# A change to a kernel

A Trainium2 kernel in raw Bass. Each change is traced through the code before it is run; then its result is given, and at the end why.

## The inputs

From the reference program:

~~~python
D_MODEL = 1024
BATCH = 1
SEQ = 512
DEPTH = 2
DEC_BATCH = 8
DEC_SEQ = 1
PAST_LEN = 4096
PAGE_SIZE = 128
R_HEADS = 4
R_DK = 128
R_DV = 128
G_HEADS = 4
G_EXP = 128
G_DV = 128
M_INNER = 2 * D_MODEL
M_HEADS = 4
M_DH = M_INNER // M_HEADS
M_CONV = 4
QKV_BLOCK = 4
D_FF = 2816
CHUNK = 64
EPS = 1e-6
ROPE_BASE = 10000.0
N_EVEN = (DEPTH + 1) // 2
N_ODD = DEPTH // 2
EVEN_IN = 2 * R_HEADS * (R_DK + R_DV) + 2 * G_HEADS * (G_EXP + G_DV)
EVEN_OUT = R_HEADS * R_DV + G_HEADS * G_DV
kernel_name = 'hybrid_retention_hgrn2_mlstm_macaron_step'
~~~

The reference program's inputs, by name, type and shape:

~~~text
x_prompt: float32 [1, 512, 1024]
x_sample: float32 [8, 1, 1024]
state_ret: float32 [8, 1, 4, 128, 128]
state_hgrn: float32 [8, 1, 4, 128, 128]
state_mlstm_C: float32 [8, 1, 4, 512, 512]
state_mlstm_n: float32 [8, 1, 4, 512]
state_mlstm_m: float32 [8, 1, 4]
state_mlstm_conv: float32 [8, 1, 3, 2048]
norm_g: float32 [2, 3, 1024]
final_norm_g: float32 [1024]
ffn_w_gate: float32 [2, 2, 1024, 2816]
ffn_w_up: float32 [2, 2, 1024, 2816]
ffn_w_down: float32 [2, 2, 2816, 1024]
ev_w_in: float32 [1, 1024, 4096]
ev_w_out: float32 [1, 1024, 1024]
ret_norm_g: float32 [1, 4, 128]
hg_norm_g: float32 [1, 4, 128]
hg_lb_logits: float32 [3, 512]
ml_w_in: float32 [1, 1024, 4096]
ml_conv_w: float32 [1, 4, 2048]
ml_conv_b: float32 [1, 2048]
ml_w_q: float32 [1, 512, 4, 4]
ml_w_k: float32 [1, 512, 4, 4]
ml_w_v: float32 [1, 512, 4, 4]
ml_w_ig: float32 [1, 6144, 4]
ml_b_ig: float32 [1, 4]
ml_w_fg: float32 [1, 6144, 4]
ml_b_fg: float32 [1, 4]
ml_norm_g: float32 [1, 4, 512]
ml_skip: float32 [1, 2048]
ml_w_down: float32 [1, 2048, 1024]
~~~

## The kernel

This version passes the check below. Parts that the changes do not touch are left out, as marked.

~~~python
import math
from contextlib import ExitStack
import numpy as np
import concourse.bass as bass
from concourse import mybir
F32 = mybir.dt.float32
F32R = mybir.dt.float32r
U32 = mybir.dt.uint32
ALU = mybir.AluOpType
ACT = mybir.ActivationFunctionType
AX = mybir.AxisListType
P = 128
DM = 1024
KD = DM // P
TP = 512
NS = 8
T = TP + NS
HT = T // 2
NC = TP // P
# ... lines 20 to 22 left out
NH = 4
MI = 2048
KM = MI // P
DH = MI // NH
PAST = 4096
EPS = 1e-6
# ... lines 29 to 32 left out
V_CW, V_CB, V_MG, V_SK = 0, 64, 80, 96
V2_ROWS = 112
C_ID, C_CAUS, C_BD, C_SEL, C_EYE = 0, 128, 256, 288, 800
C_PERS = C_EYE + NS * NS
# ... lines 37 to 42 left out
def shape_tables():
    pers = np.zeros((P, C_PERS), np.float32)
# ... lines 45 to 73 left out
def hybrid_trunk(nc, a, o):
    ctx = ExitStack()
    with ctx:
        sems = {}
        def S(name):
            if name not in sems:
                sems[name] = ctx.enter_context(nc.semaphore("s_" + name))
            return sems[name]
# ... lines 82 to 86 left out
        def place(name, shape, dt=F32, at=None):
            size = (int(np.prod(shape[1:])) * 4 + 31) // 32 * 32
            offset = cur[0] if at is None else at
            if at is None:
                cur[0] += size
            assert offset + size <= avail, (name, offset + size, avail)
            return nc.alloc_sbuf_tensor_at("m_" + name, list(shape), dt, offset=base + offset)
        x = place("x", [P, KD, T])
        pers = place("pers", [P, C_PERS])
        vec1 = place("vec1", [P, V1_ROWS])
        vec2 = place("vec2", [P, V2_ROWS])
        ones = place("ones", [P, P])
        lbv = place("lbv", [P, 8, NH])
        acc = place("acc", [P, T])
        rstd = place("rstd", [P, T])
        tmp = [place(f"tmp{i}", [P, T]) for i in range(4)]
# ... lines 103 to 144 left out
        xm = place("xm", [P, KM, T])
        xc = place("xc", [P, KM, T])
        zz = place("zz", [P, KM, T])
# ... lines 148 to 151 left out
        c_stage = place("c_stage", [NS * 3, MI], at=tail)
        gwr = place("gwr", [P, 2, 3, KM, 4, 4], at=h_end)
        gwp = place("gwp", [P, KM, 4, 4], at=h_end + 6144)
        assert h_end + 6144 + 1024 <= h_at + 3 * KM * T * 4
        y_hi = place("y_hi", [P, KM, T], F32R, at=h_at)
        y_lo = place("y_lo", [P, KM, T], F32R, at=h_at + KM * T * 4)
        n_row = place("n_row", [NH, 2, TP])
        n_tok = place("n_tok", [NS * NH, DH])
# ... lines 160 to 173 stand in the diff
        k_tok = place("k_tok", [P, NC, DH])
        m_vtok = place("m_vtok", [P, NC, DH])
        assert cur[0] <= n_end
        cur[0] = w_at
        CR = 8
# ... lines 179 to 193 stand in the diff
            return ps[:, 2 * i:2 * i + 2, 0:HT]
        def two(ap):
            return ap.rearrange("p (a b) -> p a b", a=2)
        ident = pers[:, C_ID:C_ID + P]
# ... lines 198 to 208 left out
        def _(sp):
            sp.dma_start(pers[:, :], a["c_pers"]).then_inc(S("ld_pers"), 16)
# ... lines 211 to 219 left out
            for r0, src, i in rows:
                sp.dma_start(v_stage[r0:r0 + src.shape[0], i, :], src).then_inc(S("ld_vec"), 16)
            for c in range(NC):
                sp.dma_start(x_tok[:, c, :], a["x_prompt"][0, c * P:(c + 1) * P, :]).then_inc(S("ld_x"), 16)
            sp.dma_start(x_tok[0:NS, NC, :], a["x_sample"][:, 0, :]).then_inc(S("ld_x"), 16)
            def load(u, slot, src, kt, first=False):
                if not first:
                    sp.wait_ge(S("w_lo"), u - 1)
# ... lines 228 to 251 left out
            sp.wait_ge(S("w_mm"), first_unit["out_e"])
            for r, name in enumerate(("state_ret", "state_hgrn")):
                if r:
                    sp.wait_ge(S("st_sent"), 16)
                sp.dma_start(st_in[:, :, :], a[name].rearrange("b n h k v -> k (b n h) v")).then_inc(S("ld_st"), 16)
            sp.wait_ge(S("st_sent"), 32)
# ... lines 258 to 261 left out
            sp.wait_ge(S("w_mm"), first_unit["out_o"])
            sp.wait_ge(S("conv_sent"), 16 * 3)
# ... lines 264 to 266 left out
            for n in range(NH * NS * 4 + CR):
                if n >= CR:
                    sp.wait_ge(S("c_new"), n - CR + 1)
                    sp.dma_start(o["C_s"][memory(n - CR)], c_ring[:, n % CR, :]).then_inc(S(f"c_slot{n % CR}"), 16)
                m = n - 2
                if n < CR:
                    m = n
                elif n < CR + 2 or m >= NH * NS * 4:
                    continue
                if m >= CR:
                    sp.wait_ge(S(f"c_slot{m % CR}"), 32 * (m // CR))
                    sp.wait_ge(S("c_q"), m - CR + 1)
# ... lines 279 to 285 stand in the diff
        @block.gpsimd
        def _(pool):
            nc.gpsimd.memset(ones[:, :], 1.0).then_inc(S("ones"), 1)
            pool.wait_ge(S("x_add"), 2 * KD)
            pool.dma_start(tab[:, :], a["c_even"]).then_inc(S("ld_tab"), 16)
            for h in range(2 * NH):
                pool.wait_ge(S("st_out"), h + 1)
                pool.dma_start(o[("ret_p", "hgrn_p")[h // NH]][0, 0, h % NH], st_out[:, h, :]).then_inc(S("st_p_sent"), 16)
            for r, name in enumerate(("ret_s", "hgrn_s")):
                pool.wait_ge(S("st_new"), NS * NH * (r + 1))
                pool.wait_ge(S("st_q"), r + 1)
                pool.dma_start(o[name].rearrange("b n h k v -> k (b n h) v"), st_in[:, :, :]).then_inc(S("st_sent"), 16)
# ... lines 298 to 312 left out
            pool.dma_start(o["conv_s"][:, 0, 0:2, :], a["state_mlstm_conv"][:, 0, 1:3, :]).then_inc(S("conv_sent"), 16)
            pool.wait_ge(S("conv_o"), 4)
            pool.dma_start(o["conv_p"][0, 0], conv_o[0:3, :]).then_inc(S("conv_sent"), 16)
            pool.dma_start(o["conv_s"][:, 0, 2, :], conv_o[3:11, :]).then_inc(S("conv_sent"), 16)
            with nc.allow_non_contiguous_dma(reason="a few numbers"):
# ... lines 318 to 327 stand in the diff
            for c in range(5):
                rows = P if c < NC else NS
                dst = o["y_prompt"][0, c * P:(c + 1) * P, :] if c < NC else o["y_sample"][:, 0, :]
                pool.wait_ge(S("y_out"), 2 * (c + 1))
                pool.dma_start(dst, y_tok[0:rows, c, :]).then_inc(S("sent"), 16)
            for name, n in (("sent", 9), ("st_p_sent", 8), ("st_sent", 2), ("conv_sent", 3), ("cp_sent", 16)):
                pool.wait_ge(S(name), 16 * n)
        @block.scalar
        def _(act):
            done = [0]
            def link(ins):
                done[0] += 1
                ins.then_inc(S("act_own"), 1)
                act.wait_ge(S("act_own"), done[0])
            def hi(u, j, kt, first=False):
# ... lines 343 to 345 left out
                nc.scalar.activation(w_hi[:, j % 2, 0:kt * P], w_raw[:, j % 2, 0:kt * P], ACT.Copy).then_inc(S("w_hi"), 1)
            def norm(s, last=False):
                act.wait_ge(S("var"), s + 1)
                nc.scalar.activation(rstd[:, :], rstd[:, :], ACT.Sqrt).then_inc(S("std"), 1)
                for k in range(KD):
                    if not last:
                        act.wait_ge(S("xn_f"), KD * s + k + 1)
                        nc.scalar.activation(n_hi[:, k, :], tmp[k % 2][:, :], ACT.Copy).then_inc(S("xn_hi"), 1)
            def square(xs, d, dd):
                act.wait_ge(S("x_add"), KD * xs + d + 1)
                act.wait_ge(S("ones"), 1)
                nc.scalar.activation(tmp[2 + dd][:, :], x[:, bass.ds(d, 1), :].rearrange("p a t -> p (a t)"), ACT.Square)\
                    .then_inc(S("x_sq"), 1)
            def up(n):
                u0, f0 = first_unit[f"up{n}"], KF * n
                def body(i, last=False, first=False):
                    for c in range(2):
                        hi(u0 + 4 * i + 2 * c + 1, 2 * c + 1, KD, first and c == 0)
                        act.wait_ge(S("w_mm"), u0 + 4 * i + 2 * c + 1)
                        nc.scalar.activation(two(tmp[c][:, :]), pair(2 * c), ACT.Silu).then_inc(S("silu"), 1)
                        hi(u0 + 4 * i + 2 * c + 2, (2 * c + 2) % 4, KU if last and c == 1 else KD)
                        act.wait_ge(S("h_f"), f0 + 2 * i + c + 1)
                        act.wait_ge(S("ones"), 1)
                        nc.scalar.activation(h_hi[:, bass.ds(2 * i + c, 1), :].rearrange("p a t -> p (a t)"), tmp[2 + c][:, :],
                                             ACT.Copy).then_inc(S("h_hi"), 1)
# ... lines 371 to 397 left out
            for u in range(32):
# ... lines 399 to 403 left out
                if g < 2:
                    if u >= 2:
                        act.wait_ge(S("e_rot"), u - 1)
                    dst = (rq, rk)[g]
# ... lines 408 to 414 left out
                else:
                    dst, func = {2: (rv, ACT.Copy), 3: (rg, ACT.Silu), 4: (gq, ACT.Silu), 6: (gi, ACT.Copy),
# ... lines 417 to 455 left out
            for t in range(2 * NH + 2):
# ... lines 457 to 463 left out
                if 1 <= t <= 2 * NH:
                    act.wait_ge(S("hn_v"), t)
                    nc.scalar.activation(tmp[2 + (t - 1) % 2][:, :], tmp[2 + (t - 1) % 2][:, :], ACT.Sqrt).then_inc(S("hn_sd"), 1)
                if t >= 2:
                    act.wait_ge(S("hn_y"), t - 1)
                    nc.scalar.activation(n_hi[:, t - 2, :], (rv, gi)[(t - 2) // NH][:, (t - 2) % NH, :], ACT.Copy).then_inc(S("hn_hi"), 1)
# ... lines 470 to 479 left out
            nc.scalar.activation(cbuf[:, :, :], ps[:, 7, 0:KM * NS * 3].rearrange("p (k c) -> p k c", k=KM), ACT.Copy).then_inc(S("cbuf"), 1)
            u0 = first_unit["in_o"]
            for u in range(32):
                if u < 31:
                    hi(u0 + u + 1, (u + 1) % 4, KD)
                if 1 <= u <= KM:
                    act.wait_ge(S("o_cv"), u)
                    nc.scalar.activation(xc[:, u - 1, :], tmp[(u - 1) % 2][:, :], ACT.Silu).then_inc(S("o_xc"), 1)
                act.wait_ge(S("w_mm"), u0 + u + 1)
                if u < KM:
                    nc.scalar.activation(two(xm[:, u, :]), pair(u % 4), ACT.Copy).then_inc(S("o_ev"), 1)
                else:
                    nc.scalar.activation(two(zz[:, u - KM, :]), pair(u % 4), ACT.Silu).then_inc(S("o_z"), 1)
            act.wait_ge(S("gt_f"), 1)
            link(nc.scalar.activation(gx4, lf4, ACT.Abs))
            link(nc.scalar.activation(gx4, gx4, ACT.Exp, scale=-1.0))
            nc.scalar.activation(gx4, gx4, ACT.Ln, bias=1.0).then_inc(S("gt_l"), 1)
            act.wait_ge(S("gt_m"), 1)
            nc.scalar.activation(n_row[:, 1, :], n_row[:, 1, :], ACT.Exp).then_inc(S("gt_e"), 1)
# ... lines 499 to 505 stand in the diff
            for i in range(4):
# ... lines 507 to 520 stand in the diff
                act.wait_ge(S("o_wc"), h + 1)
                for c in range(NC):
                    act.wait_ge(S("o_tok"), 5 * h + c + 1)
# ... lines 524 to 530 stand in the diff
                    last = nc.scalar.activation(m_e[:, 0:P], m_d, ACT.Exp, bias=gc[:, c, h:h + 1])
# ... lines 532 to 561 stand in the diff
            hi(first_unit["out_o"], 0, KM // 2)
            down("out_o", KM // 2, 2, KD)
            norm(5)
# ... lines 565 to 574 left out
        def _(dve):
            done = [0]
            v = nc.vector
            def link(ins):
                done[0] += 1
                ins.then_inc(S("dve_own"), 1)
                dve.wait_ge(S("dve_own"), done[0])
            def lo(u, j, kt):
                dve.wait_ge(S("w_hi"), u + 1)
                v.tensor_tensor(w_lo[:, j % 2, 0:kt * P], w_raw[:, j % 2, 0:kt * P],
                                w_hi[:, j % 2, 0:kt * P].bitcast(F32), ALU.subtract).then_inc(S("w_lo"), 1)
            def acc_clear(xs):
                if xs:
                    dve.wait_ge(S("ssq"), xs)
                v.memset(acc[:, :], 0.0).then_inc(S("x_acc"), 1)
            def acc_add(xs, d, dd):
                dve.wait_ge(S("x_sq"), KD * xs + d + 1)
                dve.wait_ge(S("x_acc"), (KD + 1) * xs + d + 1)
                v.tensor_tensor(acc[:, :], acc[:, :], tmp[2 + dd][:, :], ALU.add).then_inc(S("x_acc"), 1)
            def norm(s, last=False):
                dve.wait_ge(S("ssq"), s + 1)
                v.tensor_scalar(two(rstd[:, :]), pair(3), 1.0 / DM, EPS, ALU.mult, ALU.add).then_inc(S("var"), 1)
# ... lines 597 to 677 left out
            for u in range(32):
# ... lines 679 to 681 left out
                if g < 2:
                    dve.wait_ge(S("e_sw"), u + 1)
                    dst, s = (rq, rk)[g][:, h, :], (1.0, float(P) ** -0.5)[g]
# ... lines 685 to 693 left out
            for h in range(NH):
# ... lines 695 to 697 left out
                at = 0
# ... lines 699 to 707 left out
            for h in range(NH):
# ... lines 709 to 755 left out
                for c in range(1, NC):
                    dst = e_s[:, c, :] if c < NC - 1 else st_out[:, NH + h, :]
# ... lines 758 to 823 left out
            for u in range(32):
# ... lines 825 to 841 left out
                if u == KM + 2:
                    dve.wait_ge(S("gt_mm"), 1)
                    v.tensor_copy(two(g8), pair(3)[0:NS]).then_inc(S("gt_g8"), 1)
                    dve.wait_ge(S("gt_fg"), 1)
                    dve.wait_ge(S("ld_b4"), 48)
                    v.tensor_scalar(two(lf4), pair(3)[0:NH], b4[:, 1:2], None, ALU.add).then_inc(S("gt_f"), 1)
# ... lines 848 to 851 left out
            link(v.tensor_tensor_scan(bb, ones[0:NH, 0:1].to_broadcast([NH, TP]), lf4[:, 0:TP], 0.0, ALU.mult, ALU.add))
            link(v.tensor_tensor(gg4, gg4, bb, ALU.subtract))
            link(v.tensor_tensor_scan(n_row[:, 0, :], gg4, gg4, 0.0, ALU.max, ALU.max))
            v.tensor_tensor(b4[:, 2:3], bb[:, TP - 1:TP], n_row[:, 0, TP - 1:TP], ALU.add)
            link(v.scalar_tensor_tensor(n_row[:, 1, :], bb, -1.0, n_row[:, 0, :], ALU.mult, ALU.subtract))
            link(v.tensor_scalar(n_row[:, 0, :], n_row[:, 0, :], -1.0, None, ALU.mult))
            link(v.tensor_tensor(m4[:, 5, :], lf4[:, TP:T], m4[:, 0, :], ALU.add))
            link(v.tensor_tensor(m4[:, 1, :], m4[:, 5, :], gi4[:, TP:T], ALU.max))
            link(v.tensor_tensor(m4[:, 2, :], m4[:, 5, :], m4[:, 1, :], ALU.subtract))
# ... lines 861 to 888 stand in the diff
                    dve.wait_ge(S("o_e"), NC * h + c + 1)
                    dve.wait_ge(S("o_s"), NC * h + c + 1)
                    v.tensor_tensor(m_p[:, at:at + n], ps[:, 4 + c % 2, 0:n], m_e[:, 0:n], ALU.mult).then_inc(S("o_p"), 1)
                    at += n
# ... lines 893 to 944 stand in the diff
            up(3)
            down("dn3", KU, 2, None, 0.5)
            norm(6, True)
        @block.tensor
        def _(pe):
            mm = nc.tensor.matmul
# ... lines 951 to 961 left out
            def norm(s):
                pe.wait_ge(S("ones"), 1)
# ... lines 964 to 1000 left out
            for h in range(NH):
# ... lines 1002 to 1014 left out
                at = 0
# ... lines 1016 to 1103 left out
            pe.wait_ge(S("o_xc"), KM)
# ... lines 1105 to 1121 left out
            pe.wait_ge(S("o_z"), KM)
# ... lines 1123 to 1129 left out
            nc.tensor.transpose(ps[0:NS, 2, 0:NH], m4[:, 3, :], ident[0:NH, 0:NH])
            sel = lambda h: pers[0:NH, C_SEL + h * P:C_SEL + (h + 1) * P]
            for h in range(NH):
                last = mm(ps[:, 3, h * 3 * NS:(h + 1) * 3 * NS], sel(h), m4[:, 2:5, :].rearrange("p r b -> p (r b)"), start=True, stop=True)
            last.then_inc(S("gt_c"), 1)
            for i in range(4):
                for j in range(4):
                    last = nc.tensor.transpose(ps[0:11, 4 + i, j * P:(j + 1) * P], xm[:, 4 * i + j, TP - 3:T], ident)
# ... lines 1138 to 1155 stand in the diff
                    cols = slice(c * P, (c + 1) * P) if c < NC else slice(TP, T)
                    m = P if c < NC else NS
                    if c == NC:
                        pe.wait_ge(S("o_tke"), 5 * h + c)
                    for j in range(4):
                        js = slice(j * P, (j + 1) * P)
                        if c < NC:
# ... lines 1163 to 1233 stand in the diff
            down("dn3", KU, 2, h_hi, h_lo, "h_lo", 3 * KF)
            norm(6)
            pe.wait_ge(S("xn_f"), KD * 7)
            for c in range(5):
# ... lines 1238 to 1263 left out
~~~

## The check

Each version is built for the chip and then run in the instruction-level simulator with its race detector on. The run must end, and the outputs must be finite and agree with the reference within bounds. A version can fail by a data race, a semaphore race, a deadlock, NaN or inf, wrong values, a read of memory that it has not written, or a refusal by the build. The simulator fills memory that was never written with NaN and refuses most reads of bytes that still belong to an earlier tile. The race detector takes semaphore waits and drains, with what follows from them, as order. Queue order serves between TensorE's matmuls and transposes, except in the row-tile case below; on another engine it does not order a compute instruction's write after an earlier compute instruction's read, whatever the distance. It also counts as data races, when nothing orders them, two engines on one PSUM bank and 32-partition quadrant, reads included; two matmuls from different row tiles of one tiling mode into one bank and quadrant; and two Pool instructions in which different Q7 cores both read or both write the same 16 partitions, the cores being counted from each operand's start partition. A wait on an engine's compute instruction covers its earlier compute instructions. Most reads of SBUF or PSUM bytes last written under another tensor's name are refused, padding included.

## Change 1, to the kernel above

~~~diff
--- before.py
+++ after.py
@@ -160,14 +160,15 @@
         gc = place("gc", [P, NC, NH])
         wcol = place("wcol", [P, NC])
         ab = place("ab", [P, NH, 3, NS])
-        ws8 = place("ws8", [NS, NH])
+        ws8 = place("ws8", [64, NH])
         m4 = place("m4", [NH, 6, NS])
         b4 = place("b4", [NH, 4])
         nt = place("nt", [P, 4, NS * NH])
         npo = place("npo", [P, NH * 4])
         npt = place("npt", [NH * 4, P])
         pn = place("pn", [P, 4, NS])
-        rd8 = place("rd8", [P, NS])
+        rd8 = place("rd8", [P, NH, NS])
+        mks = place("mks", [P, 2, 4, NS])
         cur[0] = n_at
         mq = place("mq", [P, 4, T])
         mk = place("mk", [P, 4, T])
@@ -179,15 +180,16 @@
         c_ring = place("c_ring", [P, CR, DH])
         bd = place("bd", [P, 3, 4, P])
         m_p = place("m_p", [P, 1280])
-        st_c = place("st_c", [P, DH])
-        v8 = place("v8", [NS, DH])
-        h8 = place("h8", [NS, DH])
+        st_c = place("st_c", [P, 2, DH])
+        r8 = place("r8", [P, DH])
+        v8 = [r8[32 * i:32 * i + NS, :] for i in range(2)]
+        h8 = r8[64:64 + NS, :]
         assert cur[0] <= w_end
         conv_o = place("conv_o", [11, MI], at=w_at)
         g8, gi4, lf4, gx4 = tmp[0][0:NS, :], tmp[1][0:NH, :], tmp[2][0:NH, :], tmp[3][0:NH, :]
         m_e, negm_b, gu_b = tmp[1][:, 0:TP], tmp[2][:, 0:TP], tmp[3][:, 0:TP]
         qm = acc[:, 0:4 * NS * NS].rearrange("p (k b c) -> p k b c", k=4, b=NS)
-        selw = acc[0:NS, 256:256 + P]
+        selw = [acc[32 * i:32 * i + NS, 256:256 + P] for i in range(2)]
         m_d = acc[:, 384:384 + P]
         ps = ctx.enter_context(nc.psum_tensor("ps", [P, 8, 512], F32))
         def pair(i):
@@ -279,7 +281,7 @@
                 sp.dma_start(c_ring[:, m % CR, :], a["state_mlstm_C"][memory(m)]).then_inc(S(f"c_slot{m % CR}"), 16)
             for i in range(CR):
                 sp.wait_ge(S(f"c_slot{i}"), 32 * (NH * NS * 4 // CR))
-            sp.wait_ge(S("o_yl"), KM)
+            sp.wait_ge(S("o_yl"), KM + 1)
             sp.wait_ge(S("cp_sent"), 16 * KM)
             down("out_o", a["ml_w_down"][0], KM // 2)
             ffn(3)
@@ -318,10 +320,12 @@
                 pool.wait_ge(S("m_out"), 1)
                 pool.dma_start(o["m_p"].rearrange("b n h -> (n h) b"), b4[:, 2:3]).then_inc(S("sent"), 16)
                 pool.dma_start(o["m_s"].rearrange("b n h -> (n h) b"), m4[:, 1, :]).then_inc(S("sent"), 16)
-            for h in range(NH):
-                for k in range(4):
-                    pool.wait_ge(S("c_out"), 4 * h + k + 1)
-                    pool.dma_start(o["C_p"][0, 0, h, k * P:(k + 1) * P, :], st_c[:, :]).then_inc(S("cp_sent"), 16)
+            pool.wait_ge(S("gt_cc"), 1)
+            for n in range(NH * NS * 4):
+                h, b = n // (4 * NS), n // 4 % NS
+                pool.wait_ge(S(f"c_slot{n % CR}"), 32 * (n // CR) + 16)
+                nc.gpsimd.tensor_scalar(c_ring[:, n % CR, :], c_ring[:, n % CR, :], ab[:, h, 0, b:b + 1], None, ALU.mult)\
+                    .then_inc(S("c_dec"), 1)
             pool.wait_ge(S("n_out"), 2)
             pool.dma_start(o["n_p"].rearrange("b n h (k p) -> (b n h k) p", p=P), npt[:, :]).then_inc(S("sent"), 16)
             pool.dma_start(o["n_s"].rearrange("b n h k -> (b n h) k"), n_tok[:, :]).then_inc(S("sent"), 16)
@@ -499,7 +503,8 @@
             nc.scalar.activation(m4[:, 2:5, :], m4[:, 2:5, :], ACT.Exp).then_inc(S("gt_e"), 1)
             act.wait_ge(S("gt_c"), 1)
             nc.scalar.activation(gc[:, :, :], ps[:, 1, 0:NC * NH].rearrange("p (c h) -> p c h", c=NC), ACT.Copy)
-            nc.scalar.activation(ws8[:, :], ps[0:NS, 2, 0:NH], ACT.Copy)
+            for i in range(2):
+                nc.scalar.activation(ws8[32 * i:32 * i + NS, :], ps[0:NS, 2, 0:NH], ACT.Copy)
             nc.scalar.activation(ab[:, :, :, :], ps[:, 3, 0:NH * 3 * NS].rearrange("p (h r b) -> p h r b", h=NH, r=3), ACT.Copy)
             nc.scalar.activation(nt[:, :, :], ps[:, 0, 0:P].rearrange("p (k n) -> p k n", k=4), ACT.Copy).then_inc(S("gt_cc"), 1)
             act.wait_ge(S("gt_cc"), 1)
@@ -507,14 +512,36 @@
                 act.wait_ge(S("conv_tr"), i + 1)
                 nc.scalar.activation(conv_o[:, i * 512:(i + 1) * 512], ps[0:11, 4 + i, :], ACT.Copy).then_inc(S("conv_o"), 1)
             KS = DH ** -0.5
+            def y_high(k):
+                act.wait_ge(S("o_y"), k + 1)
+                if k < KM:
+                    nc.scalar.activation(y_hi[:, k, 0:TP], tmp[2 + k % 2][:, 0:TP], ACT.Copy).then_inc(S("o_yh"), 1)
+                else:
+                    nc.scalar.activation(y_hi[:, :, TP:T], tmp[2][:, 0:KM * NS].rearrange("p (k b) -> p k b", k=KM), ACT.Copy)\
+                        .then_inc(S("o_yh"), 1)
+            def sample_rows(h):
+                act.wait_ge(S("c_q"), NS * 4 * (h + 1))
+                nc.scalar.activation(h8, ps[0:NS, 7, :], ACT.Copy).then_inc(S("o_h8e"), 1)
+            def new_state(h, k):
+                n = 4 * h + k
+                act.wait_ge(S("o_c"), n + 1)
+                if n >= 2:
+                    act.wait_ge(S("cp_sent"), 16 * (n - 1))
+                nc.scalar.activation(st_c[:, n % 2, :], ps[:, k % 2, :], ACT.Copy).then_inc(S("c_out"), 1)
+                act.wait_ge(S("c_out"), n + 1)
+                act.dma_start(o["C_p"][0, 0, h, k * P:(k + 1) * P, :], st_c[:, n % 2, :]).then_inc(S("cp_sent"), 16)
             for h in range(NH):
                 for t in range(8):
                     act.wait_ge(S("o_qk"), 8 * h + t + 1)
                     dst = (mq, mk)[t % 2]
-                    nc.scalar.activation(two(dst[:, t // 2, :]), pair(t % 4), ACT.Copy, scale=(1.0, KS)[t % 2]).then_inc(S("o_qke"), 1)
+                    nc.scalar.activation(two(dst[:, t // 2, :]), pair(t % 3), ACT.Copy, scale=(1.0, KS)[t % 2]).then_inc(S("o_qke"), 1)
+                    if h and t in (1, 2, 5, 7):
+                        y_high(4 * (h - 1) + (1, 2, 5, 7).index(t))
                 act.wait_ge(S("o_row"), h + 1)
-                nc.scalar.activation(negm_b, ps[:, 6, :], ACT.Copy).then_inc(S("o_nm"), 1)
-                nc.scalar.activation(gu_b, ps[:, 7, :], ACT.Copy)
+                if h:
+                    act.wait_ge(S("o_yl"), 4 * h)
+                nc.scalar.activation(negm_b, ps[:, 4, :], ACT.Copy).then_inc(S("o_nm"), 1)
+                nc.scalar.activation(gu_b, ps[:, 5, :], ACT.Copy)
                 act.wait_ge(S("o_nm"), h + 1)
                 link(nc.scalar.activation(wcol[:, :], gc[:, :, h], ACT.Exp, bias=negm_b[:, TP - 1:TP]))
                 nc.scalar.activation(wcol[:, :], wcol[:, :], ACT.Copy, scale=KS).then_inc(S("o_wc"), 1)
@@ -524,7 +551,9 @@
                     nc.scalar.activation(k_tok[:, c, :], ps[:, 2 * (c % 2), :], ACT.Copy, scale=wcol[:, c:c + 1])
                     nc.scalar.activation(m_vtok[:, c, :], ps[:, 2 * (c % 2) + 1, :], ACT.Copy).then_inc(S("o_tke"), 1)
                 act.wait_ge(S("o_tok"), 5 * h + 5)
-                nc.scalar.activation(v8[:, :], ps[0:NS, 1, :], ACT.Copy).then_inc(S("o_tke"), 1)
+                nc.scalar.activation(v8[h % 2], ps[0:NS, 1, :], ACT.Copy).then_inc(S("o_tke"), 1)
+                if h:
+                    sample_rows(h - 1)
                 for c in range(NC):
                     n = TP - c * P
                     act.wait_ge(S("o_dm"), NC * h + c + 1)
@@ -532,30 +561,28 @@
                     if n > P:
                         last = nc.scalar.activation(m_e[:, P:n], negm_b[:, (c + 1) * P:TP], ACT.Exp, bias=gc[:, c, h:h + 1])
                     last.then_inc(S("o_e"), 1)
-                for k in range(4):
-                    act.wait_ge(S("o_c"), 4 * h + k + 1)
-                    if 4 * h + k:
-                        act.wait_ge(S("cp_sent"), 16 * (4 * h + k))
-                    nc.scalar.activation(st_c[:, :], ps[:, k % 2, :], ACT.Copy).then_inc(S("c_out"), 1)
-                act.wait_ge(S("o_n"), h + 1)
-                nc.scalar.activation(npo[:, 4 * h:4 * h + 4], ps[:, 2, 0:4], ACT.Copy).then_inc(S("o_ne"), 1)
-                for n in range(h * NS * 4, (h + 1) * NS * 4):
-                    b = n // 4 % NS
-                    act.wait_ge(S(f"c_slot{n % CR}"), 32 * (n // CR) + 16)
-                    nc.scalar.activation(c_ring[:, n % CR, :], c_ring[:, n % CR, :], ACT.Copy, scale=ab[:, h, 0, b:b + 1])\
-                        .then_inc(S("c_dec"), 1)
-                act.wait_ge(S("c_q"), NS * 4 * (h + 1))
-                nc.scalar.activation(h8[:, :], ps[0:NS, 7, :], ACT.Copy).then_inc(S("o_h8e"), 1)
                 for j in range(4):
+                    if j == 2:
+                        new_state(h, 0)
+                        new_state(h, 1)
                     act.wait_ge(S("o_cen"), 4 * h + j + 1)
                     if j >= 2:
                         act.wait_ge(S("o_ss"), 4 * h + j - 1)
-                    nc.scalar.activation(tmp[j % 2][:, :], xm[:, 4 * h + j, :], ACT.Square).then_inc(S("o_sq"), 1)
+                    nc.scalar.activation(tmp[j % 2][:, 0:TP], xm[:, 4 * h + j, 0:TP], ACT.Square).then_inc(S("o_sq"), 1)
+                act.wait_ge(S("o_n"), h + 1)
+                nc.scalar.activation(npo[:, 4 * h:4 * h + 4], ps[:, 2, 0:4], ACT.Copy).then_inc(S("o_ne"), 1)
                 act.wait_ge(S("o_v"), h + 1)
-                nc.scalar.activation(rstd[:, :], rstd[:, :], ACT.Sqrt).then_inc(S("o_sd"), 1)
-                for j in range(4):
-                    act.wait_ge(S("o_y"), 4 * h + j + 1)
-                    nc.scalar.activation(y_hi[:, 4 * h + j, :], tmp[2 + j % 2][:, :], ACT.Copy).then_inc(S("o_yh"), 1)
+                nc.scalar.activation(rstd[:, 0:TP], rstd[:, 0:TP], ACT.Sqrt).then_inc(S("o_sd"), 1)
+                new_state(h, 2)
+                new_state(h, 3)
+            for j in range(4):
+                y_high(KM - 4 + j)
+            sample_rows(NH - 1)
+            act.wait_ge(S("o_cen"), 4 * NH + 1)
+            nc.scalar.activation(tmp[0][:, 0:KM * NS].rearrange("p (k b) -> p k b", k=KM), xm[:, :, TP:T], ACT.Square).then_inc(S("o_sq"), 1)
+            act.wait_ge(S("o_v"), NH + 1)
+            nc.scalar.activation(rstd[:, 0:NH * NS], rstd[:, 0:NH * NS], ACT.Sqrt).then_inc(S("o_sd"), 1)
+            y_high(KM)
             act.wait_ge(S("n_tr"), 1)
             nc.scalar.activation(npt[:, :], ps[0:NH * 4, 0, 0:P], ACT.Copy).then_inc(S("n_out"), 1)
             nc.scalar.activation(n_tok[:, :], ps[0:NS * NH, 1, :], ACT.Copy).then_inc(S("n_out"), 1)
@@ -861,28 +888,74 @@
             v.tensor_tensor(m4[:, 3, :], gi4[:, TP:T], m4[:, 1, :], ALU.subtract).then_inc(S("m_out"), 1)
             v.tensor_scalar(m4[:, 4, :], m4[:, 1, :], -1.0, None, ALU.mult).then_inc(S("gt_m"), 1)
             dve.wait_ge(S("gt_cc"), 1)
-            for h in range(NH):
+            def block_diag(h):
+                if h:
+                    dve.wait_ge(S("o_tok"), 5 * h)
                 for i in range(3):
                     ins = v.tensor_tensor(bd[:, i, :, :].rearrange("p k (n o) -> p k n o", o=4),
                                           w4[:, i, 4 * h:4 * h + 4, :].rearrange("p k (a o) -> p k a o", a=1).to_broadcast([P, 4, 32, 4]),
                                           pers[:, C_BD:C_BD + 32].rearrange("p (a n b) -> p a n b", a=1, b=1).to_broadcast([P, 4, 32, 4]),
                                           ALU.mult)
                 ins.then_inc(S("o_bd"), 1)
-                dve.wait_ge(S("o_qke"), 8 * (h + 1))
+            def spread_weights(h, b):
+                r = 32 * (h % 2)
+                v.tensor_scalar(selw[h % 2], ident[r:r + NS, r + b:r + b + 1].to_broadcast([NS, P]), ws8[r:r + NS, h:h + 1],
+                                None, ALU.mult).then_inc(S("o_sw"), 1)
+            def samples(h, b):
+                dve.wait_ge(S("o_vb"), NS * h + b + 1)
+                if b + 1 < NS:
+                    spread_weights(h, b + 1)
+                for k in range(4):
+                    n = (h * NS + b) * 4 + k
+                    dve.wait_ge(S("c_dec"), n + 1)
+                    v.scalar_tensor_tensor(c_ring[:, n % CR, :], ps[:, 6, :], mks[:, h % 2, k, b:b + 1],
+                                           c_ring[:, n % CR, :], ALU.mult, ALU.add).then_inc(S("c_new"), 1)
+            def output(k):
+                t = tmp[2 + k % 2][:, 0:TP]
+                if k % 4 >= 2:
+                    dve.wait_ge(S("o_yl"), k - 1)
+                link(v.scalar_tensor_tensor(t, xm[:, k, 0:TP], vec2[:, V_MG + k:V_MG + k + 1], rstd[:, 0:TP], ALU.mult, ALU.mult))
+                link(v.scalar_tensor_tensor(t, xc[:, k, 0:TP], vec2[:, V_SK + k:V_SK + k + 1], t, ALU.mult, ALU.add))
+                v.tensor_tensor(t, t, zz[:, k, 0:TP], ALU.mult).then_inc(S("o_y"), 1)
+                dve.wait_ge(S("o_yh"), k + 1)
+                v.tensor_tensor(y_lo[:, k, 0:TP], t, y_hi[:, k, 0:TP].bitcast(F32), ALU.subtract).then_inc(S("o_yl"), 1)
+            block_diag(0)
+            for h in range(NH + 1):
+                if h:
+                    dve.wait_ge(S("o_sd"), h)
+                    link(v.reciprocal(rstd[:, 0:TP], rstd[:, 0:TP]))
+                    output(4 * h - 4)
+                    output(4 * h - 3)
+                    samples(h - 1, 6)
+                    output(4 * h - 2)
+                    output(4 * h - 1)
+                if h < NH:
+                    dve.wait_ge(S("o_qke"), 8 * (h + 1))
+                    nh = nt[:, :, :].rearrange("p k (b h) -> p k b h", h=NH)[:, :, :, h]
+                    w3 = lambda r: ab[:, h, r:r + 1, :].to_broadcast([P, 4, NS])
+                    v.tensor_copy(mks[:, h % 2], mk[:, :, TP:T])
+                    link(v.tensor_tensor(pn[:, :, :], mk[:, :, TP:T], w3(1), ALU.mult))
+                    link(v.tensor_tensor(nh, nh, w3(0), ALU.mult))
+                    link(v.tensor_tensor(nh, nh, pn[:, :, :], ALU.add))
+                    v.tensor_tensor(pn[:, :, :], mq[:, :, TP:T], nh, ALU.mult).then_inc(S("o_pn"), 1)
+                    def diagonal(c):
+                        v.tensor_tensor(m_d, negm_b[:, c * P:(c + 1) * P], pers[:, C_CAUS:C_CAUS + P], ALU.add).then_inc(S("o_dm"), 1)
+                    dve.wait_ge(S("o_nm"), h + 1)
+                    diagonal(0)
+                if h:
+                    samples(h - 1, 7)
+                    dve.wait_ge(S("o_h8t"), h)
+                    v.tensor_tensor(xm[:, 4 * h - 4:4 * h, TP:T], ps[:, 6, 0:4 * NS].rearrange("p (k b) -> p k b", k=4),
+                                    rd8[:, h - 1:h, :].to_broadcast([P, 4, NS]), ALU.mult).then_inc(S("o_hs"), 1)
+                if h == NH:
+                    break
+                if h:
+                    dve.wait_ge(S("c_q"), NS * 4 * h)
                 for k in range(4):
                     ins = v.tensor_tensor(qm[:, k], mq[:, k:k + 1, TP:T].to_broadcast([P, NS, NS]),
                                           pers[:, C_EYE:C_EYE + NS * NS].rearrange("p (b c) -> p b c", b=NS), ALU.mult)
                 ins.then_inc(S("o_qm"), 1)
-                nh = nt[:, :, :].rearrange("p k (b h) -> p k b h", h=NH)[:, :, :, h]
-                w3 = lambda r: ab[:, h, r:r + 1, :].to_broadcast([P, 4, NS])
-                link(v.tensor_tensor(pn[:, :, :], mk[:, :, TP:T], w3(1), ALU.mult))
-                link(v.tensor_tensor(nh, nh, w3(0), ALU.mult))
-                link(v.tensor_tensor(nh, nh, pn[:, :, :], ALU.add))
-                v.tensor_tensor(pn[:, :, :], mq[:, :, TP:T], nh, ALU.mult).then_inc(S("o_pn"), 1)
-                def diagonal(c):
-                    v.tensor_tensor(m_d, negm_b[:, c * P:(c + 1) * P], pers[:, C_CAUS:C_CAUS + P], ALU.add).then_inc(S("o_dm"), 1)
-                dve.wait_ge(S("o_nm"), h + 1)
-                diagonal(0)
+                spread_weights(h, 0)
                 at = 0
                 for c in range(NC):
                     n = TP - c * P
@@ -893,52 +966,54 @@
                     if c + 1 < NC:
                         dve.wait_ge(S("o_p"), NC * h + c + 1)
                         diagonal(c + 1)
+                    if c % 2:
+                        samples(h, c // 2)
+                if h + 1 < NH:
+                    block_diag(h + 1)
                 dve.wait_ge(S("o_den"), h + 1)
-                link(v.scalar_tensor_tensor(m_e, ps[:, 6, :], -1.0, gu_b, ALU.mult, ALU.max))
-                link(v.tensor_tensor(m_e, ps[:, 6, :], m_e, ALU.max))
+                link(v.scalar_tensor_tensor(m_e, ps[:, 4, :], -1.0, gu_b, ALU.mult, ALU.max))
+                link(v.tensor_tensor(m_e, ps[:, 4, :], m_e, ALU.max))
                 link(v.reciprocal(m_e, m_e))
                 for j in range(4):
                     dve.wait_ge(S("o_num"), 4 * h + j + 1)
                     v.tensor_tensor(xm[:, 4 * h + j, 0:TP], ps[:, j, :], m_e, ALU.mult).then_inc(S("o_h"), 1)
+                    if j % 2:
+                        samples(h, 2 + j // 2)
+                dve.wait_ge(S("o_mu"), h + 1)
+                link(v.tensor_scalar(tmp[3][:, 0:TP], ps[:, 4, :], -1.0 / DH, None, ALU.mult))
+                for j in range(4):
+                    v.tensor_tensor(xm[:, 4 * h + j, 0:TP], xm[:, 4 * h + j, 0:TP], tmp[3][:, 0:TP], ALU.add).then_inc(S("o_cen"), 1)
+                samples(h, 4)
                 dve.wait_ge(S("o_ds"), h + 1)
-                link(v.scalar_tensor_tensor(rd8[:, :], ps[:, 6, 0:NS], -1.0, ab[:, h, 2, :], ALU.mult, ALU.max))
-                link(v.tensor_tensor(rd8[:, :], ps[:, 6, 0:NS], rd8[:, :], ALU.max))
-                link(v.reciprocal(rd8[:, :], rd8[:, :]))
-                def row(b):
-                    if NS * h + b:
-                        dve.wait_ge(S("o_vb"), NS * h + b)
-                    v.tensor_scalar(selw, ident[0:NS, b:b + 1].to_broadcast([NS, P]), ws8[:, h:h + 1], None, ALU.mult).then_inc(S("o_sw"), 1)
-                row(0)
-                for b in range(NS):
-                    if b + 1 < NS:
-                        row(b + 1)
-                    dve.wait_ge(S("o_vb"), NS * h + b + 1)
-                    for k in range(4):
-                        n = (h * NS + b) * 4 + k
-                        dve.wait_ge(S("c_dec"), n + 1)
-                        v.scalar_tensor_tensor(c_ring[:, n % CR, :], ps[:, 4 + b % 2, :], mk[:, k, TP + b:TP + b + 1],
-                                               c_ring[:, n % CR, :], ALU.mult, ALU.add).then_inc(S("c_new"), 1)
-                dve.wait_ge(S("o_h8t"), h + 1)
-                v.tensor_tensor(xm[:, 4 * h:4 * h + 4, TP:T], ps[:, 3, 0:4 * NS].rearrange("p (k b) -> p k b", k=4),
-                                rd8[:, :].rearrange("p (a b) -> p a b", a=1).to_broadcast([P, 4, NS]), ALU.mult).then_inc(S("o_hs"), 1)
-                dve.wait_ge(S("o_mu"), h + 1)
-                link(v.tensor_scalar(two(tmp[3][:, :]), pair(0), -1.0 / DH, None, ALU.mult))
-                for j in range(4):
-                    v.tensor_tensor(xm[:, 4 * h + j, :], xm[:, 4 * h + j, :], tmp[3][:, :], ALU.add).then_inc(S("o_cen"), 1)
+                link(v.scalar_tensor_tensor(rd8[:, h, :], ps[:, 3, 0:NS], -1.0, ab[:, h, 2, :], ALU.mult, ALU.max))
+                link(v.tensor_tensor(rd8[:, h, :], ps[:, 3, 0:NS], rd8[:, h, :], ALU.max))
+                link(v.reciprocal(rd8[:, h, :], rd8[:, h, :]))
                 dve.wait_ge(S("o_ss"), 4 * (h + 1))
-                v.tensor_scalar(two(rstd[:, :]), pair(1), 1.0 / DH, EPS, ALU.mult, ALU.add).then_inc(S("o_v"), 1)
-                dve.wait_ge(S("o_sd"), h + 1)
-                link(v.reciprocal(rstd[:, :], rstd[:, :]))
-                for j in range(4):
-                    t, k = tmp[2 + j % 2][:, :], 4 * h + j
-                    dve.wait_ge(S("o_cen"), 4 * (h + 1))
-                    if j >= 2:
-                        dve.wait_ge(S("o_yl"), k - 1)
-                    link(v.scalar_tensor_tensor(t, xm[:, k, :], vec2[:, V_MG + k:V_MG + k + 1], rstd[:, :], ALU.mult, ALU.mult))
-                    link(v.scalar_tensor_tensor(t, xc[:, k, :], vec2[:, V_SK + k:V_SK + k + 1], t, ALU.mult, ALU.add))
-                    v.tensor_tensor(t, t, zz[:, k, :], ALU.mult).then_inc(S("o_y"), 1)
-                    dve.wait_ge(S("o_yh"), k + 1)
-                    v.tensor_tensor(y_lo[:, k, :], t, y_hi[:, k, :].bitcast(F32), ALU.subtract).then_inc(S("o_yl"), 1)
+                v.tensor_scalar(rstd[:, 0:TP], ps[:, 5, :], 1.0 / DH, EPS, ALU.mult, ALU.add).then_inc(S("o_v"), 1)
+                samples(h, 5)
+            dve.wait_ge(S("o_mu"), NH + 1)
+            hb = tmp[3][:, 0:NH * NS]
+            link(v.tensor_scalar(hb, ps[:, 4, 0:NH * NS], -1.0 / DH, None, ALU.mult))
+            over = lambda s: s.rearrange("p (h a b) -> p h a b", h=NH, a=1).to_broadcast([P, NH, 4, NS])
+            tiles = lambda s: s[:, :, TP:T].rearrange("p (h j) b -> p h j b", h=NH)
+            v.tensor_tensor(tiles(xm), tiles(xm), over(hb), ALU.add).then_inc(S("o_cen"), 1)
+            dve.wait_ge(S("o_ss"), 4 * NH + 1)
+            rs = rstd[:, 0:NH * NS]
+            v.tensor_scalar(rs, ps[:, 5, 0:NH * NS], 1.0 / DH, EPS, ALU.mult, ALU.add).then_inc(S("o_v"), 1)
+            dve.wait_ge(S("o_sd"), NH + 1)
+            link(v.reciprocal(rs, rs))
+            flat = tmp[2][:, 0:KM * NS]
+            y4 = flat.rearrange("p (h j b) -> p h j b", h=NH, j=4)
+            y3 = flat.rearrange("p (k b) -> p k b", k=KM)
+            s3 = tmp[3][:, KM * NS:2 * KM * NS].rearrange("p (k b) -> p k b", k=KM)
+            by_tile = lambda c: vec2[:, c:c + KM].rearrange("p (k a) -> p k a", a=1).to_broadcast([P, KM, NS])
+            link(v.tensor_tensor(y4, tiles(xm), over(rs), ALU.mult))
+            v.tensor_tensor(s3, xc[:, :, TP:T], by_tile(V_SK), ALU.mult)
+            link(v.tensor_tensor(y3, y3, by_tile(V_MG), ALU.mult))
+            link(v.tensor_tensor(y3, y3, s3, ALU.add))
+            v.tensor_tensor(y3, y3, zz[:, :, TP:T], ALU.mult).then_inc(S("o_y"), 1)
+            dve.wait_ge(S("o_yh"), KM + 1)
+            v.tensor_tensor(y_lo[:, :, TP:T], y3, y_hi[:, :, TP:T].bitcast(F32), ALU.subtract).then_inc(S("o_yl"), 1)
             lo(first_unit["out_o"], 0, KM // 2)
             down("out_o", KM // 2, 2, KD, 1.0)
             norm(5)
@@ -1138,18 +1213,45 @@
                 last.then_inc(S("conv_tr"), 1)
             pe.wait_ge(S("conv_o"), 4)
             pe.wait_ge(S("gt_cc"), 1)
+            def spread(h, b):
+                pe.wait_ge(S("o_sw"), NS * h + b + 1)
+                if b:
+                    pe.wait_ge(S("c_new"), 4 * (NS * h + b))
+                elif h:
+                    pe.wait_ge(S("o_hs"), h)
+                mm(ps[:, 6, :], selw[h % 2], v8[h % 2], start=True, stop=True).then_inc(S("o_vb"), 1)
+            def samples(h, b):
+                if b + 1 < NS:
+                    spread(h, b + 1)
+                for k in range(4):
+                    n = (h * NS + b) * 4 + k
+                    pe.wait_ge(S("c_new"), n + 1)
+                    mm(ps[0:NS, 7, :], qm[:, k, b, :], c_ring[:, n % CR, :], start=b == 0 and k == 0,
+                       stop=b == NS - 1 and k == 3).then_inc(S("c_q"), 1)
+            def sample_columns(h):
+                pe.wait_ge(S("o_h8e"), h + 1)
+                for j in range(4):
+                    last = nc.tensor.transpose(ps[:, 6, j * NS:(j + 1) * NS], h8[:, j * P:(j + 1) * P], ident[64:64 + NS, 64:64 + NS])
+                last.then_inc(S("o_h8t"), 1)
             for h in range(NH):
                 pe.wait_ge(S("o_bd"), h + 1)
                 for t in range(8):
                     j = t // 2
-                    if t >= 4:
-                        pe.wait_ge(S("o_qke"), 8 * h + t - 3)
+                    if t == 0 and h:
+                        pe.wait_ge(S("c_out"), 4 * h)
+                    if t == 1 and h:
+                        pe.wait_ge(S("o_ne"), h)
+                        pe.wait_ge(S("o_v"), h)
+                    if t >= 3:
+                        pe.wait_ge(S("o_qke"), 8 * h + t - 2)
                     for i in range(2):
-                        last = mm(pair(t % 4)[:, i, :], bd[:, t % 2, j, :], xc[:, 4 * h + j, i * HT:(i + 1) * HT], start=True, stop=True)
+                        last = mm(pair(t % 3)[:, i, :], bd[:, t % 2, j, :], xc[:, 4 * h + j, i * HT:(i + 1) * HT], start=True, stop=True)
                     last.then_inc(S("o_qk"), 1)
+                    if h and t == 3:
+                        samples(h - 1, 6)
                 pe.wait_ge(S("o_qke"), 8 * (h + 1))
-                mm(ps[:, 6, :], sel(h), n_row[:, 0, :], start=True, stop=True)
-                mm(ps[:, 7, :], sel(h), n_row[:, 1, :], start=True, stop=True).then_inc(S("o_row"), 1)
+                mm(ps[:, 4, :], sel(h), n_row[:, 0, :], start=True, stop=True)
+                mm(ps[:, 5, :], sel(h), n_row[:, 1, :], start=True, stop=True).then_inc(S("o_row"), 1)
                 for c in range(5):
                     if c >= 2:
                         pe.wait_ge(S("o_tke"), 5 * h + c - 1)
@@ -1163,71 +1265,79 @@
                             mm(ps[0:m, 2 * (c % 2), js], xc[:, 4 * h + j, cols], bd[:, 1, j, :], start=True, stop=True)
                         last = mm(ps[0:m, 2 * (c % 2) + 1, js], xm[:, 4 * h + j, cols], bd[:, 2, j, :], start=True, stop=True)
                     last.then_inc(S("o_tok"), 1)
+                    if h and c == 3:
+                        samples(h - 1, 7)
+                pe.wait_ge(S("o_tke"), 5 * (h + 1))
+                if h:
+                    sample_columns(h - 1)
+                spread(h, 0)
+                pe.wait_ge(S("o_qm"), h + 1)
                 for c in range(NC):
                     if c >= 2:
                         pe.wait_ge(S("o_p"), NC * h + c - 1)
                     for j in range(4):
                         last = mm(ps[:, 4 + c % 2, 0:TP - c * P], mk[:, j, c * P:(c + 1) * P], mq[:, j, c * P:TP], start=j == 0, stop=j == 3)
                     last.then_inc(S("o_s"), 1)
-                pe.wait_ge(S("o_tke"), 5 * (h + 1))
+                samples(h, 0)
                 pe.wait_ge(S("o_p"), NC * (h + 1))
                 for v in range(-1, 4):
                     at = 0
                     for c in range(NC):
                         l = ones[:, :] if v < 0 else m_vtok[:, c, v * P:(v + 1) * P]
-                        last = mm(ps[:, 6 if v < 0 else v, c * P:TP], l, m_p[:, at:at + TP - c * P], start=c == 0, stop=c == NC - 1)
+                        last = mm(ps[:, 4 if v < 0 else v, c * P:TP], l, m_p[:, at:at + TP - c * P], start=c == 0, stop=c == NC - 1)
                         at += TP - c * P
                     last.then_inc(S("o_den" if v < 0 else "o_num"), 1)
-                pe.wait_ge(S("o_h"), 4 * (h + 1))
-                for k in range(4):
+                    if v == 1:
+                        samples(h, 1)
+                samples(h, 2)
+                def state(k):
                     if k >= 2:
                         pe.wait_ge(S("c_out"), 4 * h + k - 1)
                     for c in range(NC):
                         last = mm(ps[:, k % 2, :], k_tok[:, c, k * P:(k + 1) * P], m_vtok[:, c, :], start=c == 0, stop=c == NC - 1)
                     last.then_inc(S("o_c"), 1)
+                pe.wait_ge(S("o_h"), 4 * (h + 1))
+                for j in range(4):
+                    last = mm(ps[:, 4, :], ones[:, :], xm[:, 4 * h + j, 0:TP], start=j == 0, stop=j == 3)
+                last.then_inc(S("o_mu"), 1)
+                samples(h, 3)
+                state(0)
+                state(1)
                 for k in range(4):
                     for c in range(NC):
                         last = mm(ps[:, 2, k:k + 1], k_tok[:, c, k * P:(k + 1) * P], ones[:, 0:1], start=c == 0, stop=c == NC - 1)
                 last.then_inc(S("o_n"), 1)
                 pe.wait_ge(S("o_pn"), h + 1)
                 for k in range(4):
-                    last = mm(ps[:, 6, 0:NS], ones[:, :], pn[:, k, :], start=k == 0, stop=k == 3)
+                    last = mm(ps[:, 3, 0:NS], ones[:, :], pn[:, k, :], start=k == 0, stop=k == 3)
                 last.then_inc(S("o_ds"), 1)
-                def spread(b):
-                    pe.wait_ge(S("o_sw"), NS * h + b + 1)
-                    mm(ps[:, 4 + b % 2, :], selw, v8[:, :], start=True, stop=True).then_inc(S("o_vb"), 1)
-                spread(0)
-                pe.wait_ge(S("o_qm"), h + 1)
-                for b in range(NS):
-                    if b + 1 < NS:
-                        spread(b + 1)
-                    for k in range(4):
-                        n = (h * NS + b) * 4 + k
-                        pe.wait_ge(S("c_new"), n + 1)
-                        last = mm(ps[0:NS, 7, :], qm[:, k, b, :], c_ring[:, n % CR, :], start=b == 0 and k == 0, stop=b == NS - 1 and k == 3)
-                        last.then_inc(S("c_q"), 1)
-                pe.wait_ge(S("o_h8e"), h + 1)
-                for j in range(4):
-                    last = nc.tensor.transpose(ps[:, 3, j * NS:(j + 1) * NS], h8[:, j * P:(j + 1) * P], ident[0:NS, 0:NS])
-                last.then_inc(S("o_h8t"), 1)
-                pe.wait_ge(S("o_hs"), h + 1)
-                pe.wait_ge(S("c_out"), 4 * (h + 1))
-                for j in range(4):
-                    for i in range(2):
-                        last = mm(pair(0)[:, i, :], ones[:, :], xm[:, 4 * h + j, i * HT:(i + 1) * HT], start=j == 0, stop=j == 3)
-                last.then_inc(S("o_mu"), 1)
-                pe.wait_ge(S("o_ne"), h + 1)
                 for j in range(4):
                     pe.wait_ge(S("o_sq"), 4 * h + j + 1)
-                    for i in range(2):
-                        last = mm(pair(1)[:, i, :], ones[:, :], tmp[j % 2][:, i * HT:(i + 1) * HT], start=j == 0, stop=j == 3)
-                    last.then_inc(S("o_ss"), 1)
+                    mm(ps[:, 5, :], ones[:, :], tmp[j % 2][:, 0:TP], start=j == 0, stop=j == 3).then_inc(S("o_ss"), 1)
+                samples(h, 4)
+                state(2)
+                state(3)
+                samples(h, 5)
+            samples(NH - 1, 6)
+            samples(NH - 1, 7)
+            sample_columns(NH - 1)
+            pe.wait_ge(S("o_v"), NH)
+            pe.wait_ge(S("o_hs"), NH)
+            for j in range(4):
+                last = mm(ps[:, 4, 0:NH * NS], ones[:, :], xm[:, j::4, TP:T], start=j == 0, stop=j == 3)
+            last.then_inc(S("o_mu"), 1)
+            pe.wait_ge(S("o_sq"), 4 * NH + 1)
+            sq = tmp[0][:, 0:KM * NS].rearrange("p (k b) -> p k b", k=KM)
+            for j in range(4):
+                last = mm(ps[:, 5, 0:NH * NS], ones[:, :], sq[:, j::4, :], start=j == 0, stop=j == 3)
+            last.then_inc(S("o_ss"), 1)
+            pe.wait_ge(S("c_out"), 4 * NH)
             nc.tensor.transpose(ps[0:NH * 4, 0, 0:P], npo[:, :], ident)
             for k in range(4):
                 last = nc.tensor.transpose(ps[0:32, 1, k * P:(k + 1) * P], nt[:, k, :], ident)
             last.then_inc(S("n_tr"), 1)
             pe.wait_ge(S("n_out"), 2)
-            pe.wait_ge(S("o_yl"), KM)
+            pe.wait_ge(S("o_yl"), KM + 1)
             down("out_o", KM // 2, 2, y_hi, y_lo, None, 0)
             norm(5)
             up(3, 5)
~~~

### Trace

1. Hunks in order.
 - Placement: `ws8` becomes [64, NH], `rd8` gains a head axis, `mks` is new, `st_c` has two slots, `r8` holds `v8[0]`, `v8[1]` and `h8` at partitions 0, 32 and 64, and `selw` has two forms in `acc`.
 - SP: `o_yl` is awaited at KM + 1.
 - Pool: the `C_p` stores leave; it now scales `c_ring` and increments `c_dec`.
 - ScalarE: `ws8` is copied twice; `y_high`, `sample_rows` and `new_state` are added; `C_p` stores are issued here on `cp_sent`; qk pairs rotate by 3; rows come from banks 4 and 5.
 - VectorE: `block_diag`, `spread_weights`, `samples` and `output` interleave heads; sample columns are normalised once at the end.
 - TensorE: `spread`, `samples` and `sample_columns` use banks 6 and 7; mean and square sums use 4 and 5; the denominator uses 4; `o_ds` uses 3.

2. Are the new operands legal? `v8[1]` and `selw[1]` both start at partition 32, so `spread` has matching operand rows. `ident[r:r+NS, r+b:...]` and `ws8[r:r+NS, ...]` share a start quadrant. `h8` and `ident[64:64+NS, 64:64+NS]` both start at 64, and that block is an identity. Pool's `tensor_scalar` touches only SBUF. `ws8` rows 0..7 and 32..39 are written before `gt_cc`; rows between are never read. `acc` columns split into 0..255, 256..383 and 384..511. The w region's total cannot be formed from the printed lines.

3. Does the `c_ring` pipeline hold? For n=0 the load brings `c_slot0` to 16; Pool awaits 16, increments `c_dec`; VectorE awaits `c_dec` 1, adds and increments `c_new`; SP stores, giving 32. Load m=8 awaits `c_slot0` ≥ 32 and `c_q` ≥ 1. Pool's n=8 awaits 48. For n=127: slot 7, 32·15+16 = 496, final 512. Load and store alternate on each slot's own semaphore. `pool.wait_ge(S("gt_cc"), 1)` covers `ab`. This chain is ordered.

4. Can the interleaving lock up? Head 0: PE issues `spread(0,0)`, scores c=0..3, then `samples(0,0)`. VectorE does c=0,1, then its `samples(0,0)`, needing `o_vb` 1. PE's score 3 needs `o_p` 2, given before that. PE's `spread(0,1)` needs `o_sw` 2 and `c_new` 4, both from that call. VectorE's `samples(0,1)` comes after `o_p` 4; PE's call follows v=1. VectorE's b=2 comes after j=1 and needs `o_vb` 3, issued in PE's b=1 call. PE's `o_h` 4 wait is met before VectorE's b=3. Then mean, b=4, squares and b=5 run in matching order.
 Head 1: PE runs t=0..3, then b=6 of head 0. VectorE first needs `o_yh` 1 and 2, which ScalarE gives after t=1 and t=2. t=4 onwards follows b=6, and `y_high` at t=5 and 7 serves outputs 2 and 3. `o_yl` 4 then frees `negm_b`. VectorE's b=7 needs only `o_nm` 2; PE's b=7 after token group c=3 is met; `sample_rows(0)` awaits `c_q` 32, and the columns follow. No cycle appears. Heads 2 and 3 have the same form, and after the loop PE's b=6 and b=7 match VectorE's h == NH trip.

5. Are PSUM banks reused too early? At head 1, t=0 (banks 0, 1) awaits `c_out` 4; t=1 (banks 2, 3) awaits `o_ne` 1 and `o_v` 1, the latter after the `o_ds` readers of bank 3; t=2 (banks 4, 5) inherits `o_v` 1. t=3 awaits `o_qke` 9. Bank 4 takes the row, scores, denominator and mean, each behind `o_tke`, `o_p` or `o_h`. Bank 6 passes from row tile 0 or 32 to 64 in `sample_columns`, which awaits `o_h8e`, itself after `c_q` 32, after `c_new`. The next `spread` awaits `o_hs`. Bank 7 restarts only after `o_h8e`. Every hand-over here has its wait.

6. Are the shared SBUF rows safe? `mks[:, h % 2]` keeps samples 6 and 7 of the old head apart from the new copy. ScalarE's next `mq`/`mk` writes follow PE's waits on `o_qm` and `o_pn`. `block_diag(1)` awaits `o_tok` 5, the last `bd` reader. `qm` is rewritten only after `c_q` 32. `tmp[2]` and `tmp[3]` are handed back by `o_yl` 4. These close.

7. Does the new double buffer for `st_c` protect its slots? The lines are `if n >= 2: act.wait_ge(S("cp_sent"), 16 * (n - 1))`, the copy into `st_c[:, n % 2, :]`, `act.wait_ge(S("c_out"), n + 1)` and `act.dma_start(...).then_inc(S("cp_sent"), 16)`.
 n=0: no store wait; store 0 starts from slot 0. n=1: no store wait; store 1 starts from slot 1. n=2: the wait is `cp_sent` ≥ 16, then slot 0 is overwritten. Stores 0 and 1 may both be in flight, and both raise `cp_sent`. Sixteen can be, say, 10 increments from store 0 and 6 from store 1, with store 0 still reading slot 0.
 The Trainium skill's DMA page says exactly this: a DMA's increment comes as separate +1s from independent engines, two DMAs in flight on one semaphore can satisfy the earlier one's threshold together, and each in-flight slot needs its own.

8. Does something else order store 0 before n=2? Between n=1 and n=2 ScalarE awaits `o_cen`, `o_ss`, `o_n`, `o_v` and `o_c`, all compute. SP awaits `cp_sent` 16·KM only after its loop, and Pool awaits the full sum at its end. Being on one issuing queue gives no completion order by the same page. The old lines awaited `16 * (4h + k)`, the sum of every store then issued, so they had one meaning.
 A middle trip: n=9 awaits 128 with stores 7 and 8 possibly open. The last: n=15 awaits 224 with 13 and 14 open. The ambiguity recurs at every trip from 2 on.

9. The tail: `hb` uses `tmp[3]` columns 0..31, `s3` columns 128..255; `o_cen` and `o_ss` reach 17, `o_v` and `o_sd` 5, `o_yl` 17, equal to the new waits. `rs` overwrites `rstd` after the final `output` has linked its read. The strided operand `xm[:, j::4, TP:T]` gives 4·8 = 32 columns for a 32-column output. Nothing here comes before step 7.

10. Weighing: the banks, the head interleaving and the `c_ring` hand-over are ordered. The `cp_sent` wait is structurally ambiguous on every schedule from head 0's third state tile. It would be expected as a semaphore race, since different stores' increments can meet the wait; the resulting overwrite of `st_c` slot 0 is its data-race shadow and ranks second. A hidden space limit or shape check remains a smaller risk.

Verdict before the run: it fails with a semaphore race (chance of passing: 10 in 100).

### Result

The version failed with a semaphore race.

~~~text
SemaphoreRace: Activation (I-3145) waits for semaphore $121 s_cp_sent >= 16, which can be met by Activation (I-3128) (incremented it to 16) and also by Activation (I-3132) (incremented it to 32): on hardware the wait may pass after either.
~~~

## Trying a fix

Step 7 found this: the wait `s_cp_sent >= 16` is the one at n=2. I-3128 and I-3132, recorded at 16 and 32, are stores 0 and 1. Each `st_c` slot needs its own semaphore, and the two waits on the full sum must follow.

~~~diff
--- before.py
+++ after.py
@@ -283,5 +283,6 @@
                 sp.wait_ge(S(f"c_slot{i}"), 32 * (NH * NS * 4 // CR))
             sp.wait_ge(S("o_yl"), KM + 1)
-            sp.wait_ge(S("cp_sent"), 16 * KM)
+            for i in range(2):
+                sp.wait_ge(S(f"cp_sent{i}"), 16 * (KM // 2))
             down("out_o", a["ml_w_down"][0], KM // 2)
             ffn(3)
@@ -335,5 +336,5 @@
                 pool.wait_ge(S("y_out"), 2 * (c + 1))
                 pool.dma_start(dst, y_tok[0:rows, c, :]).then_inc(S("sent"), 16)
-            for name, n in (("sent", 9), ("st_p_sent", 8), ("st_sent", 2), ("conv_sent", 3), ("cp_sent", 16)):
+            for name, n in (("sent", 9), ("st_p_sent", 8), ("st_sent", 2), ("conv_sent", 3), ("cp_sent0", 8), ("cp_sent1", 8)):
                 pool.wait_ge(S(name), 16 * n)
         @block.scalar
@@ -527,8 +528,8 @@
                 act.wait_ge(S("o_c"), n + 1)
                 if n >= 2:
-                    act.wait_ge(S("cp_sent"), 16 * (n - 1))
+                    act.wait_ge(S(f"cp_sent{n % 2}"), 16 * (n // 2))
                 nc.scalar.activation(st_c[:, n % 2, :], ps[:, k % 2, :], ACT.Copy).then_inc(S("c_out"), 1)
                 act.wait_ge(S("c_out"), n + 1)
-                act.dma_start(o["C_p"][0, 0, h, k * P:(k + 1) * P, :], st_c[:, n % 2, :]).then_inc(S("cp_sent"), 16)
+                act.dma_start(o["C_p"][0, 0, h, k * P:(k + 1) * P, :], st_c[:, n % 2, :]).then_inc(S(f"cp_sent{n % 2}"), 16)
             for h in range(NH):
                 for t in range(8):
~~~

Before n reuses a slot, exactly n // 2 stores have been issued on that slot's semaphore, so 16 * (n // 2) needs them all. The last values are 128 and 128, which SP and Pool await. The patch needs one semaphore more. A left-out use of `cp_sent` would lock up, but none is likely. The larger risk is a second fault in the interleaved heads or the numbers, although steps 3 to 6 and 9 show those waits in place. Chance of passing: 80 in 100.

The patched version passed the check.

The patched version passed, which confirms that one semaphore per `st_c` slot removes the ambiguous count and that no second fault showed (it was not run on a chip). The patch cures the fault and adds no more order than needed: two stores may still be in flight, and nothing of the change is given up. Only one semaphore is added. The other printed uses of `cp_sent`, the waits on SP and Pool, were mended too.

## Why change 1 failed

The deciding rule comes from the Trainium skill's DMA page: one semaphore per in-flight slot, because partial completions of a later DMA can fill the count that was meant for an earlier one. The first kernel used one slot and awaited the sum of all stores issued so far, which left the count one meaning.

A chip could be harmed too: by that page the shared count can pass while store 0 is still reading slot 0, so `C_p` could receive the third tile's values (not run).

The trace in hindsight. The forecast was right. Step 7 decided it, with the n=0, 1, 2 trips and the threshold of 16 that the message then printed; step 8 ruled out another order through the waits between n=1 and n=2, and its later thresholds recount correctly. Step 2 left the w region's total open because some placements are left out; the build did not refuse the kernel. The patched version keeps the interleaving, bank reuse and `c_ring` chain of steps 3 to 6 and passed with them, which settles them for the simulator only. One detail in step 5 is wrong: it puts the row in bank 4 behind `o_tke`, `o_p` or `o_h`, but the row matmuls wait on `pe.wait_ge(S("o_qke"), 8 * (h + 1))`. The hand-over is still ordered and the verdict does not rest on it. Step 4 is loose in two places. TensorE issues its square sums before `samples(h, 4)`, while VectorE runs `samples(h, 4)` before it awaits `o_ss`, so the two orders do not match; no cycle follows, because `o_cen` and the spread for b=4 are both given earlier. VectorE's b=7 of head 0 also needs `o_vb` 8, which comes from TensorE's b=6 call, and `c_dec` up to 32, not only `o_nm` 2.

To carry over. When a single staging buffer becomes two and the store wait is relaxed by one, check whether two DMAs in flight now share a semaphore; a threshold below the sum of all issued increments does not say which one landed, unless the DMAs it leaves out were issued only after the counted ones were known to have landed.
